# A change to a kernel

A Trainium2 kernel in raw Bass. Each change is traced through the code before it is run; then its result is given, and at the end why.

## The inputs

From the reference program:

~~~python
D_MODEL = 1024
BATCH = 1
SEQ = 256
DEPTH = 2
CHUNK = 64
Q_BLOCK = 128
NORM_EPS = 1e-6
RWKV_HEADS = 8
RWKV_HEAD_DIM = 64
RWKV_WIDTH = RWKV_HEADS * RWKV_HEAD_DIM
DECAY_LORA = 64
ICLR_LORA = 64
GATE_LORA = 128
DECAY_SCALE = math.exp(-0.5)
LNX_EPS = 64e-5
MLA_HEADS = 8
Q_LORA = 384
KV_LORA = 256
QK_NOPE = 64
QK_ROPE = 32
V_HEAD = 64
ROPE_THETA = 10000.0
D_FF = 2816
N_EXPERTS = 8
TOP_K = 2
D_FF_EXPERT = 3584
N_DENSE = (DEPTH + 1) // 2
N_MOE = DEPTH // 2
SHIFT_SIZES = (RWKV_WIDTH, RWKV_WIDTH, RWKV_WIDTH, DECAY_LORA, ICLR_LORA, GATE_LORA)
REST_SIZES = (Q_LORA, KV_LORA, QK_ROPE, D_MODEL, D_MODEL)
SHIFT_WIDTH = sum(SHIFT_SIZES)
IN_WIDTH = SHIFT_WIDTH + sum(REST_SIZES)
HEAD_DIM = 64
A_HEADS = 8
IDX_HEADS = 4
IDX_DIM = 64
TOPK_MAX = 256
B_HEADS = 4
B_VDIM = 2 * HEAD_DIM
D_A = A_HEADS * HEAD_DIM
D_B = B_HEADS * B_VDIM
FFN_HIDDEN = -(-8 * D_MODEL // (3 * 256)) * 256
EPS = 1e-6
DENSE_Q_BLOCK = 128
SPARSE_Q_BLOCK = 32
POS_OFFSET_MAX = 4096
def setup_inputs(seed=0):
    out = dict(first_inputs(seed))
    for name, value in second_inputs(seed + 1).items():
        if name != "x":
            out[name + "_2"] = value
    return out
def setup_inputs(seed=0):
    import zlib
    import numpy as np
    out = dict(_drawn_inputs(seed))
    spreads = {}
    factors = {'a0': 3.275,
     'k_k': 4.222,
     'lnx_g': 3.534,
     'lnx_b': 4.752,
     'q_norm': 7.506,
     'kv_norm': 3.501,
     'router_b': 3.096,
     'a_q_norm_2': 8.0,
     'a_k_norm_2': 8.0,
     'idx_k_norm_2': 3.684,
     'b_q_norm_2': 4.416,
     'b_k_norm_2': 4.991,
     'b_subln_2': 3.488}
    for name, (base, spread) in spreads.items():
        noise = np.random.default_rng([zlib.crc32(name.encode()), seed]).standard_normal(out[name].shape)
        drawn = base * np.exp(spread * noise) if base else spread * noise
        out[name] = __import__('jax').numpy.asarray(drawn.astype(out[name].dtype))
    for name, factor in factors.items():
        out[name] = (out[name] * factor).astype(out[name].dtype)
    return out
~~~

## The kernel

This version passes the check below. Parts that the changes do not touch are left out, as marked.

~~~python
import math
from contextlib import ExitStack
import numpy as np
import concourse.bass as bass
import concourse.mybir as mybir
F32 = mybir.dt.float32
I32 = mybir.dt.int32
ALU = mybir.AluOpType
ACT = mybir.ActivationFunctionType
AX = mybir.AxisListType
P = 128
T = 256
TT = T // P
D = 1024
KD = D // P
# ... lines 16 to 22 left out
SHIFT_M = 14
SHIFT_W = SHIFT_M * P
FF = 2816
FF_E = 3584
EXPERTS = 8
FW = 256
SLOTS = 6
NB = 4
# ... lines 31 to 37 left out
STRIP = 32
# ... lines 39 to 47 left out
LATE = NS * STRIP - 3 * STRIP
FE = 512
CHUNKS_E = FF_E // FE
WIDE = 5
WAYS = 512
# ... lines 53 to 103 left out
    def put(name, a, rows=slice(0, P)):
# ... lines 105 to 145 left out
class Turns:
    def __init__(self, n):
        self.n, self.pos, self.done, self.per = n, 0, [0] * n, 0
    def next(self):
        b = self.pos % self.n
        self.pos += 1
        k = self.done[b]
        self.done[b] += 1
        return b, k, self.per
    def start(self, per):
        self.pos = -(-self.pos // self.n) * self.n
        self.before, self.per = list(self.done), per
# ... lines 158 to 160 left out
        self.done = [b + trips * (d - b) for b, d in zip(self.before, self.done)]
def build(nc, A, out):
    ctx = ExitStack()
    with ctx:
        def sb(name, shape, dt=F32):
            return ctx.enter_context(nc.sbuf_tensor(name, shape, dt))
        def sem(name):
            return ctx.enter_context(nc.semaphore(name))
        ring = sb("ring", [P, SLOTS, 2048])
# ... lines 170 to 176 left out
        sh = sb("sh", [P, SHIFT_M, T])
# ... lines 178 to 193 left out
        bank = [ctx.enter_context(nc.psum_tensor(f"bank{i}", [P, 512], F32)) for i in range(NB)]
        accum = ctx.enter_context(nc.psum_tensor("accum", [P, KD, T], F32))
        area = [b[:, :] for b in bank] + [accum[:, 2 * i:2 * i + 2, :].rearrange("p j t -> p (j t)") for i in range(4)]
        ring_loaded = [sem(f"ring_loaded{i}") for i in range(SLOTS)]
# ... lines 198 to 200 left out
        dve_step, act_step = sem("dve_step"), sem("act_step")
        silu_ready = sem("silu_ready")
        acc_full = sem("acc_full")
# ... lines 204 to 212 left out
        h_ready = sem("h_ready")
# ... lines 214 to 244 left out
        x_squared, squares_added = sem("x_squared"), sem("squares_added")
        state_ready = sem("state_ready")
        tanh_w = sem("tanh_w")
        up_in = sem("up_in")
        vectors_in, vectors_first = sem("vectors_in"), sem("vectors_first")
        vectors_zeroed = sem("vectors_zeroed")
# ... lines 251 to 256 stand in the diff
            sent[name] = sent.get(name, 0) + 1
            return 1
        def counts_of(who):
# ... lines 260 to 262 left out
            def next_of(name, per=1):
                k = heard[who, name] = heard.get((who, name), 0) + per
                return k
            def read_out(key):
                b, k, per = used_banks[key]
                return drained[b], count(k + 1, per)
            def full(key):
                b, k, per = used_banks[key]
                return filled[b], count(k + 1, per)
            def stepped():
                steps[0] += 1
                return steps[0]
            return reg, count, next_of, read_out, full, stepped
        def psum_of(key):
            return area[used_banks[key][0]]
        def reader_of(key):
            return drained[used_banks[key][0]]
        W4 = w4[:, :]
        def slot4(i, n=1):
            return W4[:, i * 1024:(i + n) * 1024]
        def tiles(i, n):
            return W4[:, i * 1024:i * 1024 + n * T].rearrange("p (j t) -> p j t", t=T)
        def chunk_heads(i):
            return slot4(i)[:, 0:512].rearrange("p (h t) -> p h t", t=64)
        def c(name, lo=0, hi=None):
# ... lines 288 to 317 left out
        Z4, T4, Loff = [chunk_heads(2), chunk_heads(15)], [chunk_heads(3), chunk_heads(14)], [chunk_heads(6), chunk_heads(1)]
# ... lines 319 to 324 left out
        bon = tiles(19, 4)
        yT, ysq = tiles(14, 4), tiles(15, 4)
        sq = h
        MV = sh[:, 0:4, :].rearrange("p (a b) t -> p a (b t)", a=TT)
        U = sh[:, 4:8, :].rearrange("p (a b) t -> p a (b t)", a=TT)
        sqk, rsk, sqa, rsy = tiles(16, 4), tiles(17, 4), tiles(0, 5), tiles(18, 4)
        rs = tiles(2, 8)
        mrg1 = tiles(12, 8)
        qraw, qsin, qrot, krot = tiles(0, 8), tiles(2, 8), tiles(4, 8), tiles(6, 8)
        mvn = slot4(8).rearrange("p (a n) -> p a n", a=TT)
        sm1, pb1, pT1 = (slot4(i)[:, 0:768].rearrange("p (b n) -> p b n", b=2) for i in (9, 10, 1))
        oT1 = tiles(15, 4)
        tmp1 = tiles(16, 4)
# ... lines 338 to 343 stand in the diff
        wide = [ring[:, 2 * i:2 * i + 2, :].rearrange("p a n -> p (a n)") for i in range(3)] + \
            [W4[:, wide_at + 4096 * i:wide_at + 4096 * (i + 1)] for i in range(2)]
        h_nat = sg[:, 0:8, :].rearrange("p (a k) t -> p a (k t)", a=TT)
        pick_in = sh[:, 0:6, :].rearrange("p j t -> p (j t)").rearrange("p (a s) -> p a s", a=TT)
        pick_out = sh[:, 6:12, :]
# ... lines 349 to 354 left out
        def hidT(j, lo, hi):
            return h[:, 2 * j:2 * j + 2, :].rearrange("p m t -> p (m t)")[:, lo:hi] if j < 4 else \
# ... lines 357 to 380 left out
        keys, ranks, ids, key_of, left, most, more, need = (words(8) for _ in range(8))
        upto, before, base, nth_at, nth_rank = (words(8) for _ in range(5))
# ... lines 383 to 403 left out
        def _(pe):
            reg, count, next_of, read_out, full, stepped = counts_of("pe")
            banks, beside, slots = Turns(NB), ([3], [0] * 4), Turns(SLOTS)
            release, wide_release = [], []
            def mm(o, lhsT, rhs, start=True, stop=True, last=False, skip=False):
                ins = nc.tensor.matmul(o, lhsT, rhs, start=start, stop=stop, skip_group_check=skip)
                if wide_release and not last:
                    ins.then_inc(wide_used[wide_release.pop(0)], 1)
                elif release and not last:
                    ins.then_inc(ring_used[release.pop(0)], 1)
                return ins
# ... lines 415 to 430 left out
            def take_at(key, b):
                if b >= NB:
                    k = beside[1][b - NB]
                    beside[1][b - NB] += 1
                else:
                    k = banks.done[b]
                    banks.done[b] += 1
                used_banks[key] = b, k, 0
                if k:
                    pe.wait_ge(drained[b], k)
                return area[b], filled[b]
            def piece(kc, n=None):
                s, k, per = slots.next()
                n = n or 2048 // kc
                pe.wait_ge(ring_loaded[s], count(k + 1, per) * 16)
                return s, (lambda k0, lo, hi: ring[:, s, k0 * n + lo:k0 * n + hi])
# ... lines 447 to 450 left out
            def sumsq(tag, groups, src=sq, take=take):
                pe.wait_ge(squared, next_of("squared"))
                for g, js in enumerate(groups):
                    t, f = take(tag + (g,))
                    contract(t[:, 0:T], len(js), lambda k: ones[:, :], lambda k: src[:, js[k], :]).then_inc(f, 1)
            def sums(tag, mat, n, src, take=take):
# ... lines 457 to 476 left out
            def attention(tag, q_of, k_of, v_of, rows, take_scores, beside=None, first=None):
# ... lines 478 to 497 left out
                for hd in range(n):
# ... lines 499 to 512 left out
                    mm(t[rows(hd), P:T], v_of(hd, 1), pT[:, hd % 2, T:T + P], False, True, last=True,
                       skip=True).then_inc(f, 1)
# ... lines 515 to 524 left out
            def first_norm_sums(tag):
                place = []
                def pair(p):
                    if p == 0:
                        place.extend(take(tag + (0,)))
                    t, f = place
                    pe.wait_ge(x_squared, next_of("x_squared"))
                    for k in (2 * p, 2 * p + 1):
                        ins = mm(t[:, 0:T], ones[:, :], sq[:, k, :], k == 0, k == KD - 1, last=k == KD - 1)
                    if p == 3:
                        ins.then_inc(f, 1)
# ... lines 536 to 551 left out
            def norm_sums(tag, take=take, single=False):
                def pair(p):
                    if p < 3:
                        return
                    t, f = zeroed_columns(tag + (0,), take)
                    one_ = ones[:, 0:1]
                    if single:
                        pe.wait_ge(squares_added, next_of("squares_added"))
                        column_sums(t, 0, sq, one_)
                        pe.wait_ge(x_squared, next_of("x_squared", 4))
                        column_sums(t, 6, sq, one_)
                        pe.wait_ge(x_squared, next_of("x_squared"))
                    else:
                        pe.wait_ge(squares_added, next_of("squares_added"))
                        column_sums(t, 0, sq, one_)
                        column_sums(t, 1, sq, one_)
                        pe.wait_ge(x_squared, next_of("x_squared", 3))
                        column_sums(t, 4, sq, one_)
                        column_sums(t, 5, sq, one_)
                        pe.wait_ge(x_squared, next_of("x_squared"))
                        column_sums(t, 6, sq, one_)
                        pe.wait_ge(x_squared, next_of("x_squared"))
                    column_sums(t, 7, sq, one_, True).then_inc(f, 1)
                    norm_rows(tag, 2, take)
                    keep_busy(4 if tag[0] in ("n1", "n2") else 2)
                return pair
            def two_norm_sums():
                def pair(p):
                    if p < 3:
                        return
                    (t0, f0), (t1, f1) = zeroed_columns(("nf", 0)), zeroed_columns(("m1", 0, 0))
                    keep_busy(8)
                    pe.wait_ge(squares_added, next_of("squares_added"))
                    for k, squares in ((0, 6), (6, 2), (7, 2)):
                        pe.wait_ge(x_squared, next_of("x_squared", squares))
                        column_sums(t1, k, sq, c("eps", 0, 1))
                        ins = column_sums(t1, k, sqg, ones[:, 0:1], k == 7)
                    ins.then_inc(f1, 1)
                    for k in (0, 6, 7):
                        ins = column_sums(t0, k, sq, ones[:, 0:1], k == 7)
                    ins.then_inc(f0, 1)
                    norm_rows(("m1", 0), 2)
                    norm_rows(("nf",), 6)
                return pair
            def normed_h(k):
                pe.wait_ge(h_ready, next_of("h_ready"))
                return h[:, k, :]
            def project_tile(tag, kt, src, at, held):
# ... lines 600 to 604 left out
                contract(t[:, 0:T], kt, lambda k: w(k, m * P, m * P + P), lambda k: src[:, k, :]).then_inc(f, 1)
                if m == 16 // kt - 1:
                    release.append(s)
            def project(tag, kt, src, pair=None, parts=None):
                def part(at, k):
                    if parts and at == 0:
                        pe.wait_ge(parts, next_of("merged"))
                    return src[:, k, :]
                n = 2048 // kt
                for q in range(D // n):
                    s, w = piece(kt)
                    for m in range(n // P):
                        at = q * (n // P) + m
                        t, f = take(tag + (at,))
                        contract(t[:, 0:T], kt, lambda k: w(k, m * P, m * P + P), lambda k: part(at, k)).then_inc(f, 1)
# ... lines 620 to 624 left out
            def ffn_up(key, first):
                s1, w1 = piece(8)
                s3, w3 = piece(8)
                for m in range(2):
                    t, f = take(key + (m,))
                    for half, w in ((0, w1), (1, w3)):
                        for k in range(KD):
                            moving = normed_h(k) if first and m == half == 0 else h[:, k, :]
                            ins = mm(t[:, half * T:half * T + T], w(k, m * P, m * P + P), moving,
                                     k == 0, k == KD - 1, last=(half == 1 and k == KD - 1))
                    ins.then_inc(f, 1)
                release.extend([s1, s3])
            def ffn_down(key, b, opens=False):
                s2, w2 = piece(2)
# ... lines 639 to 644 left out
            def ffn_last(key, b, pair):
                s2, w2 = piece(2)
                for k in range(2):
                    pe.wait_ge(*read_out(key + (k,)))
                for m in range(KD):
# ... lines 650 to 652 left out
                    if m % 2:
                        ins.then_inc(acc_full, one("acc_full"))
# ... lines 655 to 668 left out
            def folded_columns():
                pe.wait_ge(*read_out(("mods",)))
                t, f = take(("mod_columns",))
                for w in range(2):
                    for m in range(2):
                        ins = mm(t[:, 24 * w + 12 * m:24 * w + 12 * m + 12], mods_rows[:, w * T + m * P:w * T + (m + 1) * P],
                                 c("pick_q"), last=True, skip=True)
                ins.then_inc(f, 1)
            def ffn(key, rows, pair):
                n, mods = FF // FW, key == ("ffn", 0)
                for i in range(n):
                    ffn_up(key + (i,), i == 0)
                    if mods and i == n - 1:
                        fold_mods()
                    if i == 0:
                        pe.wait_ge(*read_out(rows))
                    else:
                        ffn_down(key + (i - 1,), (i - 1) % 2, i == 1)
# ... lines 687 to 692 stand in the diff
                for m in range(4):
                    ins = nc.tensor.transpose(t[:, m * P:(m + 1) * P], hid_e[:, j, m * P:(m + 1) * P], ident)
                ins.then_inc(f, 1)
            def turn_picks(n):
                t, f = take_at(("picks", n), 4 + n % 2)
# ... lines 698 to 707 left out
            def experts(norm):
# ... lines 709 to 750 left out
                def weights(n, s):
                    w = wide[n % WIDE]
                    r, q = STRIPS[s]
                    if r is not None:
                        return w[:, r * WAYS:(r + 1) * WAYS]
                    if q < NJ:
                        return w[:, bass.ds(way[q] * WAYS, WAYS)]
                    return copies[n % 2][:, q - SPARE, :]
                for n, (kind, i, k) in enumerate(PIECES):
                    first, last = (k == 0, k == KD - 1) if kind != "d" else (True, True)
# ... lines 761 to 828 left out
            first = first_norm_sums(("n1", 0))
# ... lines 830 to 841 left out
            for l in range(2):
                rest_at, mods_at, held = [0], [0], [None]
                def rest_tile():
# ... lines 845 to 850 left out
                    lo, M, at = tile
# ... lines 852 to 1092 left out
                pe.wait_ge(x_ready, next_of("x_ready", 5))
            for l in range(2):
# ... lines 1095 to 1119 left out
                def gate_tiles(tag, hd):
                    for m in GATES_AT[tag][hd + 1]:
# ... lines 1122 to 1125 left out
                        lo = m % 2 * P
                        contract(t[:, 0:T], KD, lambda k: w(k, lo, lo + P), lambda k: h[:, k, :]).then_inc(f, 1)
# ... lines 1128 to 1132 left out
                    gate_tiles("A", hd)
# ... lines 1134 to 1186 left out
                          lambda hd, kt: avn[:, kt, hd * 64:hd * 64 + 64], side, take_beside, beside_a)
                pe.wait_ge(ysub, next_of("ysub"))
                project(("ub", l), 4, oB2)
# ... lines 1190 to 1196 stand in the diff
                pe.wait_ge(x_ready, next_of("x_ready", 2))
                for a in range(TT):
                    t, f = take(("out", a, g))
# ... lines 1200 to 1203 left out
        def _(act):
            reg, count, next_of, read_out, full, stepped = counts_of("act")
            def fn(o, i, f, **kw):
                return nc.scalar.activation(o, i, f, **kw)
            def square_pair(p):
                fn(sq[:, 2 * p:2 * p + 2, :], x[:, 2 * p:2 * p + 2, :], ACT.Square).then_inc(x_squared, one("x_squared"))
# ... lines 1210 to 1235 left out
            def table_of_roots():
                fn(ncol[:, 9:10], ones[:, 0:1], ACT.Sqrt)
            def projected_squares(name, l):
# ... lines 1239 to 1243 left out
                for k in (6, 7):
                    act.wait_ge(*read_out((name, l, k)))
                    fn(sq[:, k, :], x[:, k, :], ACT.Square).then_inc(x_squared, one("x_squared"))
            def x_squares():
                table_of_roots()
                for p in range(3):
                    act.wait_ge(x_ready, next_of("x_ready"))
                    square_pair(p)
                for k in (6, 7):
                    act.wait_ge(x_ready, next_of("x_ready"))
                    fn(sq[:, k, :], x[:, k, :], ACT.Square).then_inc(x_squared, one("x_squared"))
            def shift_h(shifts):
                for j in range(KD):
                    act.wait_ge(scaled_h, next_of("scaled_h"))
                    fn(h[:, j, :], h[:, j, :], ACT.Identity, bias=shifts[:, j:j + 1]).then_inc(h_ready, one("h_ready"))
# ... lines 1259 to 1306 left out
            def gated_hidden(key, n):
                begun = 0
                for i in range(n):
                    for m in range(2):
                        act.wait_ge(*full(key + (i, m)))
                        t = psum_of(key + (i, m))
                        fn(sil[:, (2 * i + m) % 4, :], t[:, 0:T], ACT.Silu).then_inc(silu_ready, 1)
                        if key == ("ffn", 0):
                            used = mods_until(i - 1, 1) if m == 0 else mods_until(i, 0)
                            for at in range(begun, min(24, used + 3)):
                                begin_mod(at)
# ... lines 1318 to 1323 stand in the diff
            def mod_copy(l, i):
                act.wait_ge(mod_summed, next_of("mod_summed"))
                fn(mod_rows[l, i], accum[:, mod_at[l, i], :], ACT.Copy).then_inc(mod_copied, one("mod_copied"))
# ... lines 1327 to 1329 left out
            for b, name in enumerate(("positions", "positions_2")):
# ... lines 1331 to 1333 left out
            fn(cpad[:, 0:KD, 11], psum_of(("c",))[:, 0:KD], ACT.Silu).then_inc(reader_of(("c",)), 1)
            act.wait_ge(*read_out(("c",)))
            fn(small[:, 123:124], cpad[:, 0, 11:12], ACT.Copy).then_inc(silu_c, one("silu_c"))
            for l in range(2):
# ... lines 1338 to 1347 left out
                if l == 0:
# ... lines 1349 to 1353 left out
                    fn(small[:, 127:128], rope[:, 3, 0:1], ACT.Copy).then_inc(sines, one("sines"))
# ... lines 1355 to 1380 left out
                for i, m in enumerate([at for _, _, ms in B1_PIECES for _, _, at in ms]):
# ... lines 1382 to 1384 left out
                    if i == 2:
                        act.wait_ge(shifted, next_of("shifted"))
                        fn(sh[0:64, 12, :], sh[0:64, 12, :], ACT.Tanh).then_inc(tanh_w, one("tanh_w"))
                        fn(sh[:, 13, :], sh[:, 13, :], ACT.Sigmoid).then_inc(sig_g, one("sig_g"))
                    elif i == 4:
                        lora()
                    elif i == 6:
# ... lines 1392 to 1394 left out
                        fn(sqk[:, :, :], kk[:, :, :], ACT.Square).then_inc(squared, one("squared"))
# ... lines 1396 to 1404 left out
                def copy_out(key, dst):
                    act.wait_ge(*full(key))
                    fn(dst, psum_of(key)[:, 0:512], ACT.Copy).then_inc(reader_of(key), 1)
# ... lines 1408 to 1465 left out
                for hd in range(8):
                    half = slice(64 * (hd % 2), 64 * (hd % 2) + 64)
# ... lines 1468 to 1528 left out
            for p in range(3):
                act.wait_ge(x_ready, next_of("x_ready"))
                square_pair(p)
                fn(sqg[:, 2 * p:2 * p + 2, :], xg[:, 2 * p:2 * p + 2, :], ACT.Square).then_inc(x_squared, one("x_squared"))
            for k in (6, 7):
                act.wait_ge(x_ready, next_of("x_ready"))
                fn(sq[:, k, :], x[:, k, :], ACT.Square).then_inc(x_squared, one("x_squared"))
                fn(sqg[:, k, :], xg[:, k, :], ACT.Square).then_inc(x_squared, one("x_squared"))
            column_roots(("m1", 0, 0), 0, 2)
            column_roots(("nf", 0), 4)
            for l in range(2):
                if l:
                    column_roots(("m1", l, 0), 0)
                def head_squares(i):
                    g, n = HN_GROUPS[i]
                    fn(sq2[:, 0:n, :], qk[:, g:g + n, :], ACT.Square).then_inc(squared, one("squared"))
# ... lines 1545 to 1600 left out
                for _, n, kind in B2_PIECES:
# ... lines 1602 to 1623 left out
                    else:
                        for m in range(2):
                            act.wait_ge(*full(("tr", l, kind + m)))
                            nc.scalar.activation(qk[:, kind + m, :], psum_of(("tr", l, kind + m))[:, 0:T], ACT.Copy
# ... lines 1628 to 1633 left out
                act.wait_ge(*read_out(("B", l, "o", 2)))
                act.wait_ge(*read_out(("B", l, "o", 3)))
                fn(sq2[:, :, :], oB2[:, :, :], ACT.Square).then_inc(squared, one("squared"))
# ... lines 1637 to 1643 stand in the diff
            for g in range(2):
                for a in range(TT):
                    act.wait_ge(*full(("out", a, g)))
                    nc.scalar.activation(h[:, 2 * (2 * a + g):2 * (2 * a + g) + 2, :].rearrange("p j t -> p (j t)"), psum_of(("out", a, g))[:, 0:512], ACT.Copy
                                         ).then_inc(reader_of(("out", a, g)), 1)
# ... lines 1649 to 1654 left out
        def _(dve):
            reg, count, next_of, read_out, full, stepped = counts_of("dve")
            gates = Turns(1)
            V = nc.vector
            def tt(o, a, b, op):
                return V.tensor_tensor(o, a, b, op)
# ... lines 1661 to 1664 left out
            MUL, ADD, SUB = ALU.mult, ALU.add, ALU.subtract
# ... lines 1666 to 1673 left out
            def rows_of(key):
                rows = key[:-1] + ("rows",)
                dve.wait_ge(*full(rows))
                return psum_of(rows)[:, 0:T]
            def rows_read(key):
                rows = key[:-1] + ("rows",)
                at = 8 if key[0] != "nf" else 10
                V.tensor_copy(ncol[:, at:at + 1], psum_of(rows)[:, 0:1]).then_inc(reader_of(rows), 1)
            def full_norm(key, dst, gains, done, name, first=False):
# ... lines 1683 to 1687 left out
                for j in range(KD):
                    stt(dst[:, j, :], x[:, j, :], gains[:, j:j + 1], by, MUL, MUL).then_inc(done, one(name))
                if not first:
                    rows_read(key)
            def add_squares(p, both=False, more=1, until=2):
                tiles = [sq, sqg] if both else [sq]
                if p == 0 or p > until:
                    return
                dve.wait_ge(x_squared, next_of("x_squared", len(tiles) * (2 if p == 1 else 1)))
# ... lines 1697 to 1708 left out
                    next_of("x_squared", more * len(tiles))
# ... lines 1710 to 1771 left out
            def pick(s, m, k, gt_, eq_, cum_, st):
# ... lines 1773 to 1781 left out
                V.tensor_tensor_scan(cum_, c("reset")[:, 1:2].to_broadcast([P, n]), eq_, 0.0, MUL, ADD).then_inc(dve_step, 1)
# ... lines 1783 to 1789 left out
            def part_of_mod(n):
                b = n % 3
                dve.wait_ge(mod_loaded[b], (n // 3 + 1) * 16)
                for k in range(KD):
                    w, by, to = mod_in[b][:, k * T:(k + 1) * T], cpad[:, k, 11:12], mod_part[:, n, :]
# ... lines 1795 to 1808 left out
            def gated_hidden(key, n):
                parts = 0
                for i in range(n):
                    for m in range(2):
# ... lines 1813 to 1815 left out
                        _, k, per = gates.next()
                        dve.wait_ge(silu_ready, count(k + 1, per))
                        tt(hid[:, i % 2, m, :], t[:, T:2 * T], sil[:, b, :], MUL).then_inc(reader_of(key + (i, m)), 1)
                        if key == ("ffn", 0):
                            for at in range(parts, mods_until(i, m)):
                                part_of_mod(at)
# ... lines 1822 to 1827 stand in the diff
                    t, y = psum_of(("ed", i, k, j)), y_of(j)[:, k % 2 * 512:(k % 2 + 1) * 512]
                    if i or k > 1:
                        dve.wait_ge(*read_out(("ed", i, k - 2, j) if k > 1 else ("ed", i - 1, k + 6, j)))
# ... lines 1831 to 1837 left out
            def twice(ap):
                return ap.unsqueeze(1).to_broadcast([P, TT] + list(ap.shape[1:]))
# ... lines 1840 to 1848 left out
            def on_picks(a, static, dyn, own, op):
                shape = [P, NSTAT // 3, 3, STRIP]
                dst = static_slots(pick_in[:, a, :]).rearrange("p j (c i) -> p j c i", i=STRIP)
                rows = dst if own else c("row").unsqueeze(1).unsqueeze(1).to_broadcast(shape)
                first = tt(dst, rows, static[:, a, :].rearrange("p (j c) -> p j c", c=3).unsqueeze(3).to_broadcast(shape), op
# ... lines 1854 to 1856 left out
                dst = first_slots(pick_in[:, a, :])
                tt(dst, dst if own else over(c("row"), NJ), each(dyn[:, a, 0:NJ], STRIP), op)
                dst = pick_in[:, a, LATE:].rearrange("p (s i) -> p s i", i=STRIP)
                return tt(dst, dst if own else over(c("row"), 3), each(dyn[:, a, NJ:NDYN], STRIP), op)
            def route():
                index = c("index")
                ts(unpicked, picked, -UNSEL, UNSEL + 1.0, MUL, ADD).then_inc(selected, one("selected"))
                dve.wait_ge(selected, sent["selected"])
# ... lines 1865 to 1887 left out
                dve.wait_ge(grouped, sent["grouped"])
# ... lines 1889 to 1933 left out
            dve.wait_ge(cpad_zeroed, sent["cpad_zeroed"])
# ... lines 1935 to 2254 left out
            for l in range(2):
                if l:
                    full_norm(("m1", l, 0), h, col2(l, "attn_norm", 0, 8), h_ready, "h_ready")
                else:
# ... lines 2259 to 2261 left out
                    for j in range(KD):
                        stt(h[:, j, :], xg[:, j, :], col2(0, "attn_norm", j), by, MUL, MUL
                            ).then_inc(h_ready, one("h_ready"))
# ... lines 2265 to 2272 left out
                    for b in range(2):
                        tt(small[:, 8 + b:9 + b], small[:, 5 + 2 * b:6 + 2 * b], small[:, 4 + 2 * b:5 + 2 * b], SUB).then_inc(dve_step, 1)
# ... lines 2275 to 2277 left out
                def selection_scores(lo, hi, a):
                    s = sc[:, lo:hi]
                    ts(s, rl[:, 0, lo:hi], iwt[:, a, 0:1]).then_inc(dve_step, 1)
                    dve.wait_ge(dve_step, stepped())
                    for hd in range(1, 4):
                        stt(s, rl[:, hd, lo:hi], iwt[:, a, hd:hd + 1], s, MUL, ADD).then_inc(dve_step, 1)
                        dve.wait_ge(dve_step, stepped())
                    tt(s, s, c("causal", lo, hi), ADD).then_inc(dve_step, 1)
                    dve.wait_ge(dve_step, stepped())
                    V.tensor_copy(wk[:, lo:hi], s).then_inc(dve_step, 1)
                    dve.wait_ge(dve_step, stepped())
                m8 = small[:, 48:56]
                def selection_rounds(lo, hi, first, last):
                    for r in range(first, last):
                        V.max(m8, wk[:, lo:hi]).then_inc(dve_step, 1)
                        dve.wait_ge(dve_step, stepped())
                        if r < K_SEL // 8 - 1:
                            V.match_replace(wk[:, lo:hi], m8, wk[:, lo:hi], GONE).then_inc(dve_step, 1)
# ... lines 2296 to 2316 left out
                for part, (g, n) in enumerate(HN_GROUPS):
# ... lines 2318 to 2324 left out
                    dve.wait_ge(headscaled, sent["headscaled"])
# ... lines 2326 to 2366 left out
                for m in range(KD):
                    dve.wait_ge(*full(("wo2", l, m)))
                    t = psum_of(("wo2", l, m))
                    tt(x[:, m, :], t[:, 0:T], x[:, m, :], ADD).then_inc(reader_of(("wo2", l, m)), 1)
                    if m in (4, 6):
# ... lines 2372 to 2384 stand in the diff
            reg, count, next_of, read_out, full, stepped = counts_of("sp")
            slots, wide_until = Turns(SLOTS), {}
            def load(src, kc, n):
                s, k, per = slots.next()
                if k or per:
                    sp_.wait_ge(ring_used[s], k + reg[0] * per if per else k)
                if s in wide_until:
                    sp_.wait_ge(wide_used[s // 2], wide_until.pop(s))
                sp_.dma_start(ring[:, s, 0:kc * n].rearrange("p (c n) -> p c n", c=kc), src).then_inc(ring_loaded[s], 16)
            def rows(w):
                return w.rearrange("(c p) n -> p c n", p=P)
            def matrix(w, kt):
                n = 2048 // kt
                for q in range(D // n):
                    load(rows(w)[:, :, q * n:(q + 1) * n], kt, n)
            def modulation(l, i, first=0, last=12):
                for q in range(first, last):
                    load(rows(A["ada_w"][l, i])[:, :, q * 256:(q + 1) * 256], 8, 256)
            def ffn_pieces(n, w1, w3, w2):
                def down(q):
                    load(w2[q * FW:(q + 1) * FW, :].rearrange("(c p) n -> p c n", p=P), 2, D)
                for q in range(n):
                    load(rows(w1)[:, :, q * FW:(q + 1) * FW], 8, FW)
                    load(rows(w3)[:, :, q * FW:(q + 1) * FW], 8, FW)
                    if q:
                        down(q - 1)
# ... lines 2411 to 2416 stand in the diff
                for i, (at, n, _) in enumerate(B1_PIECES):
                    if l == 0 and i == 3:
                        modulation(0, 0, MOD_NOW)
                    load(rows(A["w_in"][l])[:, :, at:at + n], 8, n)
                tile, mods = 0, 0
                for what in FILL_ALL:
                    if what == "R":
                        if tile % 2 == 0:
                            at, n, _ = B1_REST[tile // 2]
                            load(rows(A["w_in"][l])[:, :, at:at + n], 8, n)
# ... lines 2427 to 2438 left out
                else:
                    sp_.wait_ge(ids_ready, next_of("ids_ready"))
                    for n, (kind, i, k) in enumerate(PIECES):
# ... lines 2442 to 2444 left out
                        if n < SLOTS // 2:
                            for half in (2 * n, 2 * n + 1):
                                sp_.wait_ge(ring_used[half], slots.done[half])
# ... lines 2448 to 2451 left out
                        for r in range(EXPERTS):
                            if kind == "d":
                                row = i * FE + k // 2 * P
                                for to, col in ((n - 1) % WIDE, 0), (n % WIDE, WAYS):
                                    src = A["moe_w2"][0, bass.ds(expert[r], 1), row:row + P, col:col + WAYS]
                                    sp_.dma_start(wide[to][:, r * WAYS:(r + 1) * WAYS], src.rearrange("o p n -> p (o n)")
                                                  ).then_inc(wide_loaded[to], 16)
                            else:
                                to = n % WIDE
                                src = A["moe_w1" if kind == "g" else "moe_w3"][0, bass.ds(expert[r], 1), k * P:(k + 1) * P, i * FE:(i + 1) * FE]
                                sp_.dma_start(wide[to][:, r * WAYS:(r + 1) * WAYS], src.rearrange("o p n -> p (o n)")
                                              ).then_inc(wide_loaded[to], 16)
                    for half in range(SLOTS):
                        wide_until[half] = -(-(len(PIECES) - half // 2) // WIDE)
            for l in range(2):
                for at, n, kind in B2_PIECES:
                    load(rows(A["w_in_2"][l])[:, :, at:at + n], 8, n)
                matrix(A["w_up_b_2"][l], 4)
# ... lines 2470 to 2476 stand in the diff
                r = src.shape[0] if len(src.shape) == 2 else 1
                pool.dma_start(vrow[row:row + r, v, col:col + n],
                               src if len(src.shape) == 2 else src.unsqueeze(0)
# ... lines 2480 to 2498 left out
            for l in range(2):
                if l:
                    b, k, _ = used_banks["g", 0, 3]
# ... lines 2502 to 2521 left out
            for l in range(2):
                for part, (g, n) in enumerate(HN_GROUPS):
                    pool.wait_ge(headscaled, len(HN_GROUPS) * l + part + 1)
# ... lines 2525 to 2537 left out
def kernel(**inputs):
# ... lines 2539 to 2543 left out
    arrays, A = {}, {}
    for name in _INS + ["consts"]:
        a = constants() if name == "consts" else _np.ascontiguousarray(inputs[name])
        arrays[f"in_{name}_dram"] = a
        A[name] = nc.dram_tensor(f"in_{name}_dram", a.shape, _mybir.dt.from_np(a.dtype), kind="ExternalInput").ap()
# ... lines 2549 to 2552 left out
~~~

## The check

Each version is built for the chip and then run in the instruction-level simulator with its race detector on. The run must end, and the outputs must be finite and agree with the reference within bounds. A version can fail by a data race, a semaphore race, a deadlock, NaN or inf, wrong values, a read of memory that it has not written, or a refusal by the build. The simulator fills memory that was never written with NaN and refuses most reads of bytes that still belong to an earlier tile.

## Change 1, to the kernel above

~~~diff
--- before.py
+++ after.py
@@ -251,6 +251,8 @@
         x_in = sem("x_in")
         x_ready = sem("x_ready")
         yg_ready = sem("yg_ready")
+        weight_sums_ready, weight_sums_used = sem("weight_sums_ready"), sem("weight_sums_used")
+        token_sums_ready, first_copied, fifth_ready = sem("token_sums_ready"), sem("first_copied"), sem("fifth_ready")
         ysub = sem("ysub")
         sent, heard, used_banks = {}, {}, {}
         def one(name):
@@ -338,6 +340,31 @@
         kpe = tiles(17, 4)
         hid = tiles(0, 4).rearrange("p (b m) t -> p b m t", b=2)
         sil = tiles(1, 4)
+        FT = FF // P
+        hidden = tiles(0, FT)
+        hidden_sums = W4[:, FT * T:2 * FT * T]
+        h_sums = W4[:, 2 * FT * T:2 * FT * T + 2048].rearrange("p (i k t) -> p i k t", i=4, t=P)
+        sums_at = 2 * FT * T + 2048
+        weight_sums = [W4[:, sums_at + 2048 * b:sums_at + 2048 * (b + 1)] for b in range(2)]
+        parts_at = sums_at + 4096
+        parts = [W4[:, parts_at + 1024 * b:parts_at + 1024 * (b + 1)].rearrange("p (i t) -> p i t", t=P) for b in range(3)]
+        DOWN_PARTS = [(0, 4), (8, 4), (16, 3)]
+        UP_UNITS, DOWN_UNITS = 2 * (FF // FW - 1), D // FW
+        UNIT_PIECES = UP_UNITS + DOWN_UNITS * len(DOWN_PARTS)
+        def hidden_sums_of(j):
+            k0, half = DOWN_PARTS[j]
+            return hidden_sums[:, k0 * T:k0 * T + 4 * half * P].rearrange("p (i k t) -> p i k t", i=4, t=P)
+        def halves_of_tokens(src, half):
+            lo, hi = src[:, 0:half, :], src[:, half:2 * half, :]
+            return lo[:, :, 0:P], lo[:, :, P:T], hi[:, :, 0:P], hi[:, :, P:T]
+        def weight_sums_of(n, half):
+            return weight_sums[n % 2][:, 0:4 * half * P].rearrange("p (i k t) -> p i k t", i=4, t=P)
+        def unit_of_piece(n):
+            if n < UP_UNITS:
+                return n, 0, True
+            unit, part = divmod(n - UP_UNITS, len(DOWN_PARTS))
+            return UP_UNITS + unit, part, part == len(DOWN_PARTS) - 1
+        weights_at = {}
         hgT = W4[:, 0:KD * SLOTS_E].rearrange("p (k s) -> p k s", k=KD)
         y_at = KD * SLOTS_E
         wide_at = y_at + NJ * D
@@ -687,6 +714,55 @@
                 if mods:
                     folded_columns()
                 ffn_last(key + (n - 1,), (n - 1) % 2, pair)
+            def seven_products(key, parts_of, unit):
+                (a, full_a), (b, full_b) = take_at(key + ("a",), 2 * (unit % 4)), (None, None)
+                for part, (n, half, src, sums, ready) in enumerate(parts_of):
+                    first, final = part == 0, part == len(parts_of) - 1
+                    s, w = piece(2 * half, FW)
+                    weights_at[key[0:2] + (n,)] = s, slots.done[s] * 16
+                    for name, count_ in ready:
+                        pe.wait_ge(name, count_)
+                    B11, B12, B21, B22 = halves_of_tokens(src, half)
+                    W = weight_sums_of(n, half)
+                    def product(o, left, right, opens, done=None):
+                        for k in range(half):
+                            ins = mm(o, left(k), right[:, k, :], opens and first and k == 0, final and k == half - 1,
+                                     last=done is not None and k == half - 1, skip=True)
+                        if done is not None:
+                            ins.then_inc(done, 1)
+                    A11, A12, A22 = (lambda k: w(k, 0, P)), (lambda k: w(half + k, 0, P)), (lambda k: w(half + k, P, FW))
+                    S1, S2, S3, S4 = ((lambda k, i=i: W[:, i, k, :]) for i in range(4))
+                    T1, T2, T3, T4 = (sums[:, i] for i in range(4))
+                    product(a[:, 0:P], A11, B11, True)
+                    product(a[:, P:2 * P], A12, B21, False)
+                    pe.wait_ge(weight_sums_ready, next_of("weight_sums_ready"))
+                    product(a[:, 2 * P:3 * P], S2, T2, False, full_a if final else None)
+                    if first:
+                        b, full_b = take_at(key + ("b",), 2 * (unit % 4) + 1)
+                    product(b[:, 0:P], S1, T1, True)
+                    if final:
+                        one("fifth_ready")
+                    product(b[:, P:2 * P], S3, T3, False, fifth_ready if final else None)
+                    one("weight_sums_used")
+                    product(b[:, 2 * P:3 * P], S4, B22, False, weight_sums_used)
+                    product(b[:, 3 * P:4 * P], A22, T4, False, full_b if final else None)
+                    release.append(s)
+            def fast_ffn(key, rows, pair):
+                ffn_up(key + (0,), True)
+                pe.wait_ge(*read_out(rows))
+                summed = next_of("token_sums_ready", 1 + len(DOWN_PARTS)) - len(DOWN_PARTS)
+                for n in range(UP_UNITS):
+                    ready = [(token_sums_ready, summed)] if n == 0 else []
+                    seven_products(key + ("unit", n), [(n, KD // 2, h[:, :, :], h_sums, ready)], n)
+                for g in range(DOWN_UNITS):
+                    parts_of = []
+                    for j, (k0, half) in enumerate(DOWN_PARTS):
+                        ready = [(token_sums_ready, summed + j + 1)] if g == 0 else []
+                        parts_of.append((UP_UNITS + g * len(DOWN_PARTS) + j, half, hidden[:, k0:k0 + 2 * half, :],
+                                         hidden_sums_of(j), ready))
+                    seven_products(key + ("unit", UP_UNITS + g), parts_of, UP_UNITS + g)
+                if pair:
+                    pair(3)
             def turn_hidden(i, j):
                 pe.wait_ge(*read_out(("eu", i, j)))
                 t, f = take_at(("eht", i, j), 4 + j % 2)
@@ -1190,7 +1266,7 @@
                 pe.wait_ge(*read_out(("A", l, "o", 7)))
                 project(("ua", l), 4, oA2)
                 project(("wo2", l), 8, mrg2, norm_sums(("m2", l), take_beside, True), merged)
-                ffn(("ffn2", l), ("m2", l, "rows"), norm_sums(("m1", 1)) if l == 0 else None)
+                fast_ffn(("ffn2", l), ("m2", l, "rows"), norm_sums(("m1", 1)) if l == 0 else None)
                 if l == 0:
                     pe.wait_ge(x_ready, next_of("x_ready", 5))
             for g in range(2):
@@ -1318,6 +1394,17 @@
                             begun = max(begun, min(24, used + 3))
             def ffn(key):
                 gated_hidden(key, FF // FW)
+            def fast_ffn(key):
+                for m in range(2):
+                    act.wait_ge(*full(key + (0, m)))
+                    fn(sh[:, m, :], psum_of(key + (0, m))[:, 0:T], ACT.Silu).then_inc(silu_ready, 1)
+                for n in range(UP_UNITS + DOWN_UNITS):
+                    unit, to = key + ("unit", n), parts[n % 3]
+                    act.wait_ge(*full(unit + ("a",)))
+                    fn(to[:, 7, :], psum_of(unit + ("a",))[:, 0:P], ACT.Copy).then_inc(first_copied, one("first_copied"))
+                    if n < UP_UNITS and n % 2 == 0:
+                        act.wait_ge(*read_out(unit + ("b",)))
+                        fn(to[:, 0:4, :], to[:, 0:4, :], ACT.Silu).then_inc(silu_ready, 1)
             def copy_folded():
                 act.wait_ge(*full(("mods",)))
                 fn(mods_rows, psum_of(("mods",)), ACT.Copy).then_inc(reader_of(("mods",)), 1)
@@ -1637,7 +1724,7 @@
                 attention(("A", l), beside_a)
                 projected_squares("wo2", l)
                 column_roots(("m2", l, 0), 0)
-                ffn(("ffn2", l))
+                fast_ffn(("ffn2", l))
                 if l == 0:
                     x_squares()
             next_of("x_ready", 4)
@@ -1822,6 +1909,118 @@
                             parts = mods_until(i, m)
             def ffn(key):
                 gated_hidden(key, FF // FW)
+            def token_sums(dst, src, half):
+                B11, B12, B21, B22 = halves_of_tokens(src, half)
+                tt(dst[:, 0], B12, B11, SUB).then_inc(dve_step, 1)
+                first = stepped()
+                tt(dst[:, 2], B22, B12, SUB)
+                dve.wait_ge(dve_step, first)
+                tt(dst[:, 1], B22, dst[:, 0], SUB).then_inc(dve_step, 1)
+                dve.wait_ge(dve_step, stepped())
+                tt(dst[:, 3], B21, dst[:, 1], SUB).then_inc(token_sums_ready, one("token_sums_ready"))
+            def fast_ffn(key, add_to_x):
+                loaded = {}
+                def weights(n):
+                    _, part, _ = unit_of_piece(n)
+                    half = KD // 2 if n < UP_UNITS else DOWN_PARTS[part][1]
+                    s, until = weights_at[key + (n,)]
+                    w = ring[:, s, 0:2 * half * FW].rearrange("p (k n) -> p k n", n=FW)
+                    A11, A12 = w[:, 0:half, 0:P], w[:, half:2 * half, 0:P]
+                    A21, A22 = w[:, 0:half, P:FW], w[:, half:2 * half, P:FW]
+                    return A11, A12, A21, A22, weight_sums_of(n, half), ring_loaded[s], until
+                def first_sum(n):
+                    A11, A12, A21, A22, S, arrived, until = weights(n)
+                    dve.wait_ge(arrived, until)
+                    if n > 1:
+                        dve.wait_ge(weight_sums_used, next_of("weight_sums_used"))
+                    tt(S[:, 0], A21, A22, ADD).then_inc(dve_step, 1)
+                    loaded[n] = stepped()
+                def middle_sums(n):
+                    A11, A12, A21, A22, S, _, _ = weights(n)
+                    tt(S[:, 2], A11, A21, SUB)
+                    dve.wait_ge(dve_step, loaded[n])
+                    tt(S[:, 1], S[:, 0], A11, SUB).then_inc(dve_step, 1)
+                    loaded[n] = stepped()
+                def last_sum(n):
+                    A11, A12, A21, A22, S, _, _ = weights(n)
+                    dve.wait_ge(dve_step, loaded[n])
+                    tt(S[:, 3], A12, S[:, 1], SUB).then_inc(weight_sums_ready, one("weight_sums_ready"))
+                def second_product(u):
+                    unit, to = key + ("unit", u), parts[u % 3]
+                    dve.wait_ge(first_copied, next_of("first_copied"))
+                    tt(to[:, 0:8:4, :], to[:, 7:8, :].to_broadcast([P, 2, P]),
+                       psum_of(unit + ("a",))[:, P:3 * P].rearrange("p (i t) -> p i t", t=P), ADD
+                       ).then_inc(reader_of(unit + ("a",)), 1)
+                def fifth_product(u):
+                    unit, to = key + ("unit", u), parts[u % 3]
+                    dve.wait_ge(*read_out(unit + ("a",)))
+                    dve.wait_ge(fifth_ready, next_of("fifth_ready"))
+                    tt(to[:, 5:7, :], to[:, 4:5, :].to_broadcast([P, 2, P]),
+                       psum_of(unit + ("b",))[:, 0:2 * P].rearrange("p (i t) -> p i t", t=P), ADD).then_inc(dve_step, 1)
+                    loaded["fifth"] = stepped()
+                def fourth_quarter(u):
+                    unit, to = key + ("unit", u), parts[u % 3]
+                    dve.wait_ge(dve_step, loaded["fifth"])
+                    tt(to[:, 3, :], to[:, 6, :], psum_of(unit + ("b",))[:, 0:P], ADD)
+                def other_quarters(u):
+                    unit, to = key + ("unit", u), parts[u % 3]
+                    dve.wait_ge(*full(unit + ("b",)))
+                    tt(to[:, 1:3, :], to[:, 5:7, :], psum_of(unit + ("b",))[:, 2 * P:4 * P].rearrange("p (i t) -> p i t", t=P),
+                       ADD).then_inc(reader_of(unit + ("b",)), 1)
+                def gated(u):
+                    _, k, _ = gates.next()
+                    dve.wait_ge(*read_out(key + ("unit", u, "b")))
+                    dve.wait_ge(silu_ready, k + 1)
+                    q = (u + 1) // 2
+                    ins = tt(hidden[:, 2 * q:2 * q + 2, :].rearrange("p j t -> p (j t)"),
+                             parts[(u - 1) % 3][:, 0:4, :].rearrange("p i t -> p (i t)"),
+                             parts[u % 3][:, 0:4, :].rearrange("p i t -> p (i t)"), MUL)
+                    for j, (k0, half) in enumerate(DOWN_PARTS):
+                        if 2 * q + 2 == k0 + 2 * half:
+                            ins.then_inc(dve_step, 1)
+                            dve.wait_ge(dve_step, stepped())
+                            token_sums(hidden_sums_of(j), hidden[:, k0:k0 + 2 * half, :], half)
+                def finished(u):
+                    if u < UP_UNITS:
+                        if u % 2:
+                            gated(u)
+                    else:
+                        dve.wait_ge(*read_out(key + ("unit", u, "b")))
+                        add_to_x(u - UP_UNITS, parts[u % 3])
+                token_sums(h_sums, h[:, :, :], KD // 2)
+                first_sum(0)
+                middle_sums(0)
+                last_sum(0)
+                for m in range(2):
+                    dve.wait_ge(*full(key + (0, m)))
+                    _, k, _ = gates.next()
+                    dve.wait_ge(silu_ready, k + 1)
+                    tt(hidden[:, m, :], psum_of(key + (0, m))[:, T:2 * T], sh[:, m, :], MUL).then_inc(reader_of(key + (0, m)), 1)
+                before = None
+                for n in range(UNIT_PIECES):
+                    u, _, final = unit_of_piece(n)
+                    more = n + 1 < UNIT_PIECES
+                    if before is not None:
+                        fifth_product(before)
+                    if more:
+                        first_sum(n + 1)
+                    if before is not None:
+                        fourth_quarter(before)
+                        other_quarters(before)
+                    if more:
+                        middle_sums(n + 1)
+                    if final:
+                        second_product(u)
+                    if more:
+                        last_sum(n + 1)
+                    if before is not None:
+                        finished(before)
+                    before = u if final else None
+                fifth_product(before)
+                fourth_quarter(before)
+                other_quarters(before)
+                finished(before)
+                next_of("weight_sums_used", 2)
             def add_y(i, k):
                 for j in range(NJ):
                     dve.wait_ge(*full(("ed", i, k, j)))
@@ -2372,13 +2571,16 @@
                         add_squares(m // 2 - 1, more=2)
                 dve.wait_ge(*read_out(("wo2", l, 7)))
                 full_norm(("m2", l, 0), h, col2(l, "ffn_norm", 0, 8), h_ready, "h_ready")
-                ffn(("ffn2", l))
-                for lo, hi in ((0, 2), (2, 4), (4, 6), (6, 7), (7, 8)) if l == 0 else ((0, 2), (2, 4), (4, 6), (6, 8)):
-                    if lo != 7:
-                        dve.wait_ge(acc_full, next_of("acc_full"))
-                    tt(x[:, lo:hi, :], x[:, lo:hi, :], accum[:, lo:hi, :], ADD).then_inc(x_ready, one("x_ready"))
-                    if l == 0 and hi == 6:
+                dve.wait_ge(h_ready, sent["h_ready"])
+                def add_to_x(g, quarters):
+                    for lo, n in ((0, 1), (1, 1)) if (l, g) == (0, 3) else ((0, 2),):
+                        m = 2 * g + lo
+                        new = quarters[:, 2 * lo:2 * lo + 2 * n, :].rearrange("p i t -> p (i t)")
+                        old = x[:, m:m + n, :].rearrange("p j t -> p (j t)")
+                        tt(old, old, new, ADD).then_inc(x_ready, one("x_ready"))
+                    if (l, g) == (0, 2):
                         add_squares(1, until=1)
+                fast_ffn(("ffn2", l), add_to_x)
                 dve.wait_ge(x_ready, sent["x_ready"])
         @block.sync
         def _(sp_):
@@ -2411,6 +2613,13 @@
                 down(n - 1)
             def ffn(w1, w3, w2):
                 ffn_pieces(FF // FW, w1, w3, w2)
+            def fast_ffn(w1, w3, w2):
+                for q in range(FF // FW):
+                    load(rows(w1)[:, :, q * FW:(q + 1) * FW], KD, FW)
+                    load(rows(w3)[:, :, q * FW:(q + 1) * FW], KD, FW)
+                for g in range(DOWN_UNITS):
+                    for k0, half in DOWN_PARTS:
+                        load(rows(w2)[:, k0:k0 + 2 * half, g * FW:(g + 1) * FW], 2 * half, FW)
             for l in range(2):
                 if l == 0:
                     modulation(0, 0, 0, MOD_NOW)
@@ -2470,7 +2679,7 @@
                 matrix(A["w_up_a_2"][l], 4)
                 matrix(A["w_out_2"][l], 8)
                 w = A["w_ffn_in_2"][l]
-                ffn(w[:, 0:FF], w[:, FF:2 * FF], A["w_ffn_out_2"][l])
+                fast_ffn(w[:, 0:FF], w[:, FF:2 * FF], A["w_ffn_out_2"][l])
         @block.gpsimd
         def _(pool):
             def vector_in(v, row, src, n=P, col=0):
~~~

### Trace

1. The diff, in order:
   - Five semaphores are added.
   - Views are added in `W4`: `hidden`, `hidden_sums`, `h_sums`, two `weight_sums`, three `parts`.
   - PE gets `seven_products` and `fast_ffn`, on areas 2*(unit%4) and the next one. The `ffn2` call is replaced.
   - ACT gets `fast_ffn`: a copy into `parts` slice 7, and Silu on even units.
   - DVE gets token sums, weight sums, recombination and a new `add_to_x`. The `acc_full` waits go.
   - SP gets a new piece order, and its `ffn2` call changes.

2. Space. FT=22, so `hidden` is columns 0-5632 and `hidden_sums` 5632-11264. `h_sums` ends at 13312, `weight_sums` at 17408 and `parts` at 20480. The existing `tiles(19, 4)` also ends at 19*1024+1024=20480, so the views fit. Other live tenants of `W4` are partly in left-out lines.

3. Algebra. S[0]=A21+A22, S[1]=S[0]-A11, S[2]=A11-A21, S[3]=A12-S[1]. T[0]=B12-B11, T[1]=B22-T[0], T[2]=B22-B12, T[3]=B21-T[1].
   - Area a holds A11·B11, A12·B21 and S2·T2. Area b holds S1·T1, S3·T3, S4·B22 and A22·T[3].
   - `to[:, 0:8:4, :]` names slices 0 and 4: C11 and U2. Slices 5 and 6 are U2+S1T1 and U2+S3T3. Slice 3 adds S1T1 to slice 6, giving C22. Slices 1:3 add S4B22 and A22T[3], giving C12 and C21; the sign of T[3] is already turned.
   - The Winograd identities hold, and slices 0:4 lie as two 256-token tiles.

4. Accumulation bits. `opens and first and k == 0` starts only the first product of each area. The Trainium skill's PSUM page says a starting matmul clears the whole bank's bits on the quadrants it writes, here all of them, so later products overwrite on first touch and then add. Down pieces 0, 1 and 2 (halves 4, 4, 3) add into the same columns with no further start. This is sound.

5. Piece counts. UP_UNITS=20, DOWN_UNITS=4, UNIT_PIECES=20+12=32. SP loads w1 and w3 for q=0..10, then 4×3 pieces of 8, 8 and 6 rows at 256 columns. PE takes two in `ffn_up`, then the 32 in the same order. `weights_at[key[0:2] + (n,)]` is filled in the PE block, which comes before DVE, and is read as `key + (n,)`. The keys match.

6. Could a weight slot be refilled while DVE reads it? PE passes `weight_sums_ready` only after `last_sum`, which follows the other sums on DVE. `release.append(s)` comes after that, so refilling waits on both readers.

7. `weight_sums_used`. For n=2 the wait is for 1, meaning piece 0's S4 products are finished. For n=31 it is for 30, meaning piece 29. The final `next_of(..., 2)` brings it to 32, so l=1 starts aligned. S4 is the last product using the sums, so the two buffers are safe.

8. `token_sums_ready`. For l=0, heard becomes 4 and `summed` is 1, so the down parts wait for 2, 3 and 4. Parts close at q=3, 7 and 10, that is u=5, 13 and 19. For l=1 the values are 5, then 6 to 8. The third token sum is in `finished(19)` at n=20, before PE needs piece 22. No cycle appears.

9. `silu_ready`. ACT gives 2+10 and DVE takes 2 plus one per odd unit, also 12. ACT's Silu of unit n needs `other_quarters(n)`, issued at n+1 before `second_product(n+1)`, which needs ACT's next copy. The order is acyclic. For `parts` reuse, `second_product(u)` follows `gated(u-2)` when u-2 is odd, which waited for Silu(u-3). When u-3 is odd, DVE itself read that buffer in `gated(u-3)`, and the `dve_step` wait in `fourth_quarter(u-2)`, on the later `fifth_product(u-2)`, covers that read. This closes.

10. DVE same-engine dependencies. Slice 4 is awaited by `read_out(unit + ("a",))`, slice 6 by `loaded["fifth"]`, and the quarters by `read_out` of b. S[0] and S[1] are awaited by `loaded[n]`. The VectorE page's warning about reads after writes is met at these reads.

11. `x_ready`. l=0 gives 1+1+1+2=5, matching ACT's three pairs and two singles and PE's 5. l=1 gives 4, matching the two output waits of 2. `add_squares(1, until=1)` follows the third. ACT's squares overwrite `h` only after the down stage, when PE has finished the up products.

12. Area a by bank. ACT waits for `full(unit + ("a",))`, on the final S2·T2 matmul. DVE waits for `first_copied`. PE has moved to area b, a different bank. PE write, ACT read and DVE read are ordered.

13. Area b by bank. Each area is [P, 512] float32, 2048 bytes, one bank. PE code: `product(b[:, P:2 * P], S3, T3, False, fifth_ready if final else None)`, then `product(b[:, 2 * P:3 * P], S4, B22, False, weight_sums_used)` and `product(b[:, 3 * P:4 * P], A22, T4, ...full_b...)`. No PE wait stands between them.
   - DVE code: `dve.wait_ge(fifth_ready, ...)`, then a read of `psum_of(unit + ("b",))[:, 0:2 * P]`.
   - Does any other wait put that read after `full_b`? `read_out(unit + ("a",))` is DVE's own earlier read of a. `full(unit + ("b",))` is first awaited in `other_quarters`, after both `fifth_product` and `fourth_quarter` have read bank b.

14. First trip. For unit 0, at n=1, DVE runs `fifth_product(0)` once `fifth_ready` is 1. PE then still has four S4 and four A22 matmuls to write into bytes 1024-2047 of the same bank. The intervening `first_sum(1)` comes after `fifth_product` and needs no earlier use. In a middle trip, n=11, `fifth_product(10)` has the same freedom. In the down stage the last part leaves three plus three matmuls. `fourth_quarter` after `first_sum(n+1)`: for n+1>1 that sum waits on `weight_sums_used` n, which covers only piece n-1's S4 products; the A22 products remain unordered.

15. Does the column split make this legal? The PSUM page says a TensorE write and a VectorE read in one bank and quadrant at once raise a collision even at disjoint columns. All 128 partitions are used on both sides, so no quadrant separates them. The bytes are disjoint and the finished columns hold right values, so a byte-only detector would see nothing. The stated check counts a PSUM bank conflict as a race.

16. Weighing. Values, counts and slots close on the printed lines. What stays open is the read of bank b between `fifth_ready` and `full_b`, which nothing orders with PE's last two products, in every unit of both layers. The forecast is a bank conflict between PE writes and DVE reads of area b. The residual chance is that the detector looks only at overlapping bytes.

Verdict before the run: it fails with a data race (chance of passing: 36 in 100).

### Result

The version failed with a data race.

~~~text
PsumBankConflict: PSUM bank conflict (core 0): DVE READ(bank1) and the earlier PE WRITE(bank1) both use PSUM bank 1, partitions 0-31, and nothing orders them: the earlier instruction is PE instruction #8786 and engine DVE is only synchronized with PE instructions through #8778.
Prior Instruction I-11102 :  PE Matmult out=[dt.float32@bank1_set+384:[[512, 128], [1, 128]]] in=[dt.float32@w4_set+13184:[[20480, 128], [1, 128]], dt.float32@ring_set+8064:[[12288, 128], [1, 128]]] start_tensor_calc=False stop_tensor_calc=True tile_size=(128, 128) tile_position=(0, 0)  update:S[filled1]++1
Current Instruction I-19280 : DVE TensorTensor wait:S[fifth_ready]>=1 out=[dt.float32@w4_set+18048:[[20480, 128], [1, 256]]] in=[dt.float32@w4_set+17920:[[20480, 128], [0, 2], [1, 128]], dt.float32@bank1_set:[[512, 128], [1, 256]]] op=AluOpType.add  update:S[dve_step]++1
~~~

## Trying a fix

Steps 13 to 15 found it: `S[fifth_ready]>=1` admits DVE's bank1 read while PE #8786 may still write A22 products. `fifth_product` must await `full_b`. Step 11 missed a deadlock: `finished(22)` awaits ACT squares, though ACT first needs unit 23, whose piece 31 sums DVE issues later.

~~~diff
--- before.py
+++ after.py
@@ -253,5 +253,5 @@
         yg_ready = sem("yg_ready")
         weight_sums_ready, weight_sums_used = sem("weight_sums_ready"), sem("weight_sums_used")
-        token_sums_ready, first_copied, fifth_ready = sem("token_sums_ready"), sem("first_copied"), sem("fifth_ready")
+        token_sums_ready, first_copied = sem("token_sums_ready"), sem("first_copied")
         ysub = sem("ysub")
         sent, heard, used_banks = {}, {}, {}
@@ -741,7 +741,5 @@
                         b, full_b = take_at(key + ("b",), 2 * (unit % 4) + 1)
                     product(b[:, 0:P], S1, T1, True)
-                    if final:
-                        one("fifth_ready")
-                    product(b[:, P:2 * P], S3, T3, False, fifth_ready if final else None)
+                    product(b[:, P:2 * P], S3, T3, False)
                     one("weight_sums_used")
                     product(b[:, 2 * P:3 * P], S4, B22, False, weight_sums_used)
@@ -1955,5 +1953,5 @@
                     unit, to = key + ("unit", u), parts[u % 3]
                     dve.wait_ge(*read_out(unit + ("a",)))
-                    dve.wait_ge(fifth_ready, next_of("fifth_ready"))
+                    dve.wait_ge(*full(unit + ("b",)))
                     tt(to[:, 5:7, :], to[:, 4:5, :].to_broadcast([P, 2, P]),
                        psum_of(unit + ("b",))[:, 0:2 * P].rearrange("p (i t) -> p i t", t=P), ADD).then_inc(dve_step, 1)
@@ -2574,4 +2572,6 @@
                 dve.wait_ge(h_ready, sent["h_ready"])
                 def add_to_x(g, quarters):
+                    if (l, g) == (0, 3):
+                        add_squares(1, until=1)
                     for lo, n in ((0, 1), (1, 1)) if (l, g) == (0, 3) else ((0, 2),):
                         m = 2 * g + lo
@@ -2579,6 +2579,4 @@
                         old = x[:, m:m + n, :].rearrange("p j t -> p (j t)")
                         tt(old, old, new, ADD).then_inc(x_ready, one("x_ready"))
-                    if (l, g) == (0, 2):
-                        add_squares(1, until=1)
                 fast_ffn(("ffn2", l), add_to_x)
                 dve.wait_ge(x_ready, sent["x_ready"])
~~~

The wait for `full_b` puts both early reads after PE's last product into area b, and PE needs no later sum to reach it. With `add_squares` moved to g=3, all 32 weight sums and ACT's last copy can precede its wait; the three `x_ready` increments it needs are already given, and the x_squared counts keep their order. The main risks are left-out lines of `add_squares` and other tenants of `W4`, which the first stop may have hidden. Chance of passing: 77 in 100.

The patched version passed the check.

The pass confirms that bank b is no longer read beside PE's writes, though not on a chip. The first hunks cure that conflict and give up the overlap of DVE's early reads of bank b with PE's last products into it. The `add_squares` hunk was not tested alone, so the deadlock is read from the code. Issuing ACT's first two squares inside its `fast_ffn` loop, after the copy of unit 22, would be another mend of that deadlock (not run). The forecast's "three `x_ready` increments it needs" is false: the printed wait needs two squares, hence two.

## Why change 1 failed

The deciding rule is in the message, and the PSUM page of the Trainium skill asks for the same guard by bank and quadrant: two engines may not use one bank and quadrant with nothing that orders them, even at disjoint columns. Before the change, DVE's final adds waited for `acc_full`, which PE gives after every second tile of `accum`, when one whole bank is finished.

By the PSUM page a chip would be harmed if the accesses overlap: `PSUM_COLLISION`, and colliding reads mostly return wrong data. Not run on a chip.

The trace in hindsight. Steps 13 and 14 decided it; the detector doubt of steps 15 and 16 is settled. Step 15, "The stated check counts a PSUM bank conflict as a race", is false of the check as printed: it names a data race but no bank conflict, and only the result shows that a bank conflict is reported as one.

Step 14, "The intervening `first_sum(1)` comes after `fifth_product`", is false: at n=1 the call is `first_sum(2)`, which waits for `weight_sums_used` 1; `first_sum(1)` ran at n=0.

Step 11, "ACT's squares overwrite `h` only after the down stage", is false but harmless: ACT may square once unit 23's area a is full, while PE still has area b products to do, and those do not read `h`.

Step 16, "What stays open is the read of bank b", is false as the whole of what was open, because step 11 missed a cycle (not run). At l=0, `finished(22)` runs at n=29, and its `add_squares(1, until=1)` waits for two `x_squared`. ACT squares only after copying unit 23, whose `full_a` needs `last_sum(31)`, issued by DVE at n=30. The patched version lacks this cycle: it calls `add_squares` at g=3, in `finished(23)`, after the loop has issued every sum.

To carry over. When a semaphore lets another engine read part of a PSUM bank early, check whether PE still has matmuls queued into the same bank and quadrant, even at other columns. When a wait moves inside a pipelined loop, check that its producer is not issued only after a loop that needs the waiter.
